# A change to a kernel

A Trainium2 kernel in raw Bass. Each change is traced through the code before it is run; then its result is given, and at the end why.

## The inputs

From the reference program:

~~~python
D_MODEL = 1024
BATCH = 1
SEQ = 256
DEPTH = 2
N_A_LAYERS = DEPTH // 2
N_B_LAYERS = DEPTH - N_A_LAYERS
RMS_EPS = 1e-6
RET_HEADS = D_MODEL // 256
RET_QK_DIM = D_MODEL // RET_HEADS
RET_V_DIM = 2 * D_MODEL // RET_HEADS
RET_IN_WIDTH = 6 * D_MODEL
RET_CHUNK = 128
RET_ROT_BASE = 10000.0
GN_EPS = 1e-6
ATT_HEADS = 16
ATT_HEAD_DIM = D_MODEL // ATT_HEADS
DIL_GROUPS = ((128, 1), (512, 4), (2048, 16))
N_GROUPS = 3
ATT_BLOCK = 128
ROPE_THETA = 500000.0
ROPE_DIMS = ATT_HEAD_DIM // 4
Q_WIDTH = N_GROUPS * ATT_HEADS * ATT_HEAD_DIM
D_FF = 2816
CONV_WIDTH = 3
MEM_LEN = 256
EPS = 1e-6
GLA_HEADS = 4
GLA_DV = 96
GLA_DK = 48
GLA_QK = GLA_HEADS * GLA_DK
GLA_WIDTH = GLA_HEADS * GLA_DV
GLA_GATE_RANK = 16
GLA_TAU = 16.0
GLA_CHUNK = 64
CONV_WIDTH_2 = 256
CONV_K = 3
MLA_HEADS = 6
MLA_NOPE = 64
MLA_ROPE = 32
MLA_V = 64
MLA_Q_RANK = 256
MLA_KV_RANK = 256
MLA_WIDTH = MLA_HEADS * MLA_V
ROPE_BASE = 10000.0
Q_BLOCK = 128
D_MIX = GLA_WIDTH + CONV_WIDTH_2 + MLA_WIDTH
def setup_inputs(seed=0):
    out = dict(first_inputs(seed))
    for name, value in second_inputs(seed + 1).items():
        if name != "x":
            out[name + "_2"] = value
    return out
def setup_inputs(seed=0):
    import zlib
    import numpy as np
    out = dict(_drawn_inputs(seed))
    spreads = {}
    factors = {'kv_norm': 3.264,
     'norm_ffn_post': 2.89,
     'ffn_conv_b': 2.833,
     'norm_mix_2': 4.492,
     'gla_b_gate_2': 44.078,
     'gla_norm_2': 64.0,
     'mla_q_norm_2': 8.0,
     'mla_kv_norm_2': 8.0,
     'norm_xattn_2': 29.041,
     'norm_mem_2': 27.652,
     'norm_final_2': 7.945}
    for name, (base, spread) in spreads.items():
        noise = np.random.default_rng([zlib.crc32(name.encode()), seed]).standard_normal(out[name].shape)
        drawn = base * np.exp(spread * noise) if base else spread * noise
        out[name] = __import__('jax').numpy.asarray(drawn.astype(out[name].dtype))
    for name, factor in factors.items():
        out[name] = (out[name] * factor).astype(out[name].dtype)
    return out
~~~

## The kernel

This version passes the check below. Parts that the changes do not touch are left out, as marked.

~~~python
from contextlib import ExitStack
import numpy as np
import concourse.bass as bass
from concourse import mybir
ALU = mybir.AluOpType
ACT = mybir.ActivationFunctionType
F32 = mybir.dt.float32
F32R = mybir.dt.float32r
I32 = mybir.dt.int32
AX_X = mybir.AxisListType.X
P = 128
SEQ = 256
NT = SEQ // P
D = 1024
KD = D // P
DEPTH = 2
RET_HEADS, RET_QK, RET_V = 4, 256, 512
RET_KT = RET_HEADS * RET_V // P
ATT_HEADS, ATT_HD, GROUPS = 16, 64, ((128, 1), (512, 4), (2048, 16))
# ... lines 20 to 22 left out
ORDER = (0, 2, 1)
# ... lines 24 to 26 left out
DIL_W = sum(DIL_KEYS)
# ... lines 28 to 34 left out
GLA_H, GLA_DK, GLA_DV, GLA_C, GLA_RANK, GLA_TAU = 4, 48, 96, 64, 16, 16.0
GQK, GV = GLA_H * GLA_DK, GLA_H * GLA_DV
NCHUNK = SEQ // GLA_C
CONV = 256
MLA_H, NOPE, MROPE, MV = 6, 64, 32, 64
MQK = NOPE + MROPE
MLA_W = MLA_H * MV
RANK = 256
# ... lines 43 to 45 left out
MIX_TILES = (0, 1, 2, 5, 6, 7, 3, 4)
# ... lines 47 to 101 left out
        step = 2 if kind == "out" else KD if len(cols) * KD == CW else 4
# ... lines 103 to 107 left out
COLS = {}
# ... lines 109 to 145 left out
    after = (same & (tok[:, None] > tok[None, :])).astype(f)
# ... lines 147 to 149 left out
def hybrid_stack(nc, x_in, wstream, cols_d, rows_in, gate_in, mem_in, pos_in, ident_d, ret_in, dil_in, sec_in, out):
    chunks, starts, _ = chunk_plan()
# ... lines 152 to 154 left out
    with ctx:
# ... lines 156 to 165 left out
        ahi, alo = ahl[:, :, 0, :], ahl[:, :, 1, :]
        bhi = sb("bhi", [P, 2 * KD, SEQ], F32R)
        blo = sb("blo", [P, 2 * KD, SEQ], F32R)
# ... lines 169 to 173 left out
        rope_c = sb("rope_c", [P, NT, MLA_H, MROPE])
        rope_s = sb("rope_s", [P, NT, MLA_H, MROPE])
        stat = sb("stat", [P, 96])
        posi = sb("posi", [P, NT], I32)
        rstd_row = sb("rstd_row", [P, SEQ])
        arena = sb("arena", [P, 13344])
        sq_sum, rstd, var_eps, half = stat[:, 0:8], stat[:, 8:16], stat[:, 16:24], stat[:, 24:32]
        mx, nmx, den, rden = stat[:, 32:34], stat[:, 34:36], stat[:, 36:38], stat[:, 38:40]
# ... lines 182 to 187 stand in the diff
        q_scale, q_nscale = stat[:, 84:86], stat[:, 86:88]
        x_var, ffn_eps = stat[:, 88:90], stat[:, 90:92]
        warm, warm_v = stat[:, 76:77], stat[:, 77:78]
        last_mx, last_nmx, last_den = stat[:, 58:60], stat[:, 92:94], stat[:, 94:96]
        mem_sq, mem_rstd = stat[:, 72:74], stat[:, 74:76]
        pair = ctx.enter_context(nc.psum_tensor("pair", [P, 2, 2, 512], F32))
        bank = ctx.enter_context(nc.psum_tensor("bank", [P, 4, 512], F32))
# ... lines 195 to 230 left out
        m_sgg, m_sgm, m_kr = cut(0, NT, GV), cut(768, NT, MLA_W), cut(1536, NT, MROPE)
        m_gqk, m_gv = cut(1600, NT, 400), cut(2400, NT, GV)
# ... lines 233 to 241 left out
        g_st = cut(8160, 3, GV)
        g_qT, g_kT = cut(9696, GLA_H, SEQ), cut(10720, GLA_H, SEQ)
        g_A = cut(11744, 2 * GLA_H, P)
# ... lines 245 to 248 left out
        ocat = xn[:, :, 0:768]
        causal = tables[:, 0:384]
        upto, after = tables[:, 384:512], tables[:, 512:640]
# ... lines 252 to 273 left out
        drained_a = [sem(f"drained_by_act{i}") for i in range(2)]
        drained_v = [sem(f"drained_by_dve{i}") for i in range(2)]
# ... lines 276 to 291 left out
        max_ready, exp_done, p_turned = sem("max_ready"), sem("exp_done"), sem("p_turned")
        pt_act, pt_dve, head_done = sem("pt_by_act"), sem("pt_by_dve"), sem("head_done")
# ... lines 294 to 297 left out
        gla_pe, gla_act, gla_dve = sem("gla_pe"), sem("gla_act"), sem("gla_dve")
        conv_act, conv_pool, conv_hi = sem("conv_act"), sem("conv_pool"), sem("conv_hi")
# ... lines 300 to 315 left out
            def next_block(self, reader):
                p = self.block % 2
                before = dict(self.by[p])
                self.block += 1
                self.by[p][reader] += 1
                return p, self.by[p][reader], before
        def part_count(c, at):
            return sum(len(ps) - 1 for ps in FIRST_PARTS[:c]) + FIRST_PARTS[c].index(at) + 1
        def mla_at(l):
            return ATT_HEADS + l * (MLA_H + MEM_H)
# ... lines 326 to 340 left out
        def _(sp):
# ... lines 342 to 372 left out
        def _(pool):
# ... lines 374 to 433 left out
            pool.wait_ge(max_ready, ATT_HEADS)
# ... lines 435 to 440 left out
            for h in range(MLA_H):
# ... lines 442 to 444 left out
                    pool.tensor_copy(rope_s[:, :, h, s], turns).then_inc(rope_tab, 1)
            scale_gates(1, 2 * ROPE_AT + 3 + MLA_H, FF_TILES - 1)
            post_rsqrt(raw_eps)
            for l in range(DEPTH):
                x_rsqrt()
                rsqrt(ssq_ready, w.up("ssq", 2 * NT), sq_sum[:, 0:2 * NT], rstd[:, 0:2 * NT], 1.0 / RANK)
                rsqrt(var_ready, w.up("var"), sq_sum[:, 0:NT * GLA_H], rstd[:, 0:NT * GLA_H], 1.0 / GLA_DV)
                pool.wait_ge(max_ready, mla_at(l) + 4)
                cw = COLS["conv_w_2"] + l * 6
                pool.tensor_tensor(c_u, c_u, rstd_sq.unsqueeze(1).to_broadcast([P, 2, SEQ]), ALU.mult).then_inc(conv_pool, 1)
                pool.wait_ge(conv_pool, w.up("conv"))
                for f in range(2):
                    pool.tensor_scalar(c_o[:, f, :], c_u[:, f, :], cols[:, cw + f * 3 + 2:cw + f * 3 + 3], None, ALU.mult).then_inc(conv_pool, 1)
                    for i, sh in ((1, 1), (0, 2)):
                        pool.wait_ge(conv_pool, w.up("conv"))
# ... lines 460 to 470 left out
                if l + 1 < DEPTH:
                    pool.wait_ge(head_done, (l + 1) * MLA_H)
# ... lines 473 to 478 left out
        def _(pe):
# ... lines 480 to 484 left out
            def begin_block(reader):
                p, _, before = w.next_block(reader)
                if before["a"]:
                    pe.wait_ge(drained_a[p], before["a"])
                if before["v"]:
                    pe.wait_ge(drained_v[p], before["v"])
                return p
# ... lines 492 to 495 left out
            def tokens(reader, hi, lo, k0=0, lhs_ready=None, between=(), tile=in_order):
                p = begin_block(reader)
                name, layer, cs, ks = chunks[w.chunk]
                wd = len(cs)
                left = (KD if len(ks) == 4 else len(ks))
                k = 0
                between = list(between)
                while k < left:
                    c = w.chunk
                    pe.wait_ge(lo_ready, c + 1)
                    slot = c % RING
                    for s in range(len(ks)):
                        if lhs_ready is not None and s % 2 == 0:
                            lhs_ready(k, k + 2)
                        sl = slice(s * wd, (s + 1) * wd)
                        for t in range(NT):
                            mm = product(pair[:, p, t, 0:wd], tile(hi[:, k0 + k, :], t), tile(lo[:, k0 + k, :], t),
                                         whi[:, slot, sl], wlo[:, slot, sl], k == 0, k == left - 1)
                        k += 1
                        if s == len(ks) - 1:
                            mm.then_inc(chunk_used, 1)
                        if s % 2 and between:
                            between.pop(0)()
                    w.chunk += 1
            def features(reader, hi, lo, k0=0, lhs_ready=None, between=()):
                p = begin_block(reader)
                between = list(between)
                for k in range(0, KD, 4):
                    c = w.chunk
                    if c >= len(FIRST_PARTS):
                        pe.wait_ge(lo_ready, c + 1)
                    slot = c % RING
                    for s in range(4):
                        if c < len(FIRST_PARTS) and s * 512 in FIRST_PARTS[c]:
                            pe.wait_ge(part_lo, part_count(c, s * 512))
                        if lhs_ready is not None and s % 2 == 0:
                            lhs_ready(k + s, k + s + 2)
                        for f in range(4):
                            sl = slice(s * 512 + f * P, s * 512 + (f + 1) * P)
                            kk = k0 + k + s
                            mm = product(pair[:, p, f // 2, (f % 2) * SEQ:(f % 2 + 1) * SEQ],
                                         whi[:, slot, sl], wlo[:, slot, sl], hi[:, kk, :], lo[:, kk, :],
                                         k + s == 0 and f % 2 == 0, k + s == KD - 1)
                        if s == 3:
                            mm.then_inc(chunk_used, 1)
                        if s % 2 and between:
                            between.pop(0)()
                    w.chunk += 1
            def up_tile(lhs_ready=None, between=(), merged=True):
                p = begin_block("v")
                between = list(between)
# ... lines 547 to 549 left out
                for k in range(KD):
                    if lhs_ready is not None and k % 2 == 0:
                        lhs_ready(k, k + 2)
                    both = ahl[:, k, :, :].rearrange("p c s -> p (c s)")
                    for f in range(2):
                        sl = slice((2 * k + f) * P, (2 * k + f + 1) * P)
                        if not merged:
                            mm = product(pair[:, p, f, 0:SEQ], whi[:, slot, sl], wlo[:, slot, sl], ahi[:, k, :], alo[:, k, :], k == 0, k == KD - 1)
                            continue
                        pe.matmul(pair[:, p, f, :], whi[:, slot, sl], both, start=k == 0, stop=k == KD - 1, skip_group_check=True)
                        mm = pe.matmul(pair[:, p, f, SEQ:2 * SEQ], wlo[:, slot, sl], ahi[:, k, :], start=False, stop=k == KD - 1, skip_group_check=True)
                    if k == KD - 1:
                        mm.then_inc(chunk_used, 1)
# ... lines 563 to 569 stand in the diff
                slot = c % RING
                if into is None:
                    into = [bank[:, 2 * t:2 * t + 2, :] for t in range(NT)]
# ... lines 573 to 579 stand in the diff
                    sl = slice(s * D + nb * 512, s * D + (nb + 1) * 512)
                    tk = slice(t * P, (t + 1) * P)
                    mm = product(into[t][:, nb, :], hi[:, k, tk], lo[:, k, tk], whi[:, slot, sl],
                                 wlo[:, slot, sl], first and s == 0, last and s == len(tiles) - 1)
                    if last and i in (len(todo) // 2 - 1, 3 * len(todo) // 4 - 1):
                        mm.then_inc(half_summed, 1)
                    if i == len(todo) - 1:
                        mm.then_inc(chunk_used, 1)
                    if (i + 1) % 4 == 0 and between:
# ... lines 589 to 598 stand in the diff
            def nothing():
                pass
            def turn(src, ks, dst):
                for i, k in enumerate(ks):
                    for t in range(NT):
                        o = dst[:, (i * NT + t) * P:(i * NT + t + 1) * P]
                        mm = pe.transpose(o, src[:, t, k * P:(k + 1) * P], ident[:, :])
                mm.then_inc(turned, 1)
# ... lines 607 to 622 left out
            def next_pair():
                p = w.block % 2
                if w.by[p]["a"]:
                    pe.wait_ge(drained_a[p], w.by[p]["a"])
                if w.by[p]["v"]:
                    pe.wait_ge(drained_v[p], w.by[p]["v"])
# ... lines 629 to 714 left out
            into = summed_in_pairs()
            base = w.at("turn") - 2 * (RET_HEADS - 1)
            last = RET_HEADS - 1
# ... lines 718 to 722 left out
            def ffn(l):
                ready = turn_rows(added, ((14, 5, 7) if l else (15, 6, 7)))
                base = w.at("gv")
                for j in range(UPS + 1):
# ... lines 727 to 731 left out
                    if j:
                        i = j - 1
                        to_model(bhi, blo, (2 * (i % 4), 2 * (i % 4) + 1), i == 0, i == UPS - 1,
                                 tile_ready=lambda s: pe.wait_ge(gv_lo, base + 2 * i + s + 1))
# ... lines 736 to 778 left out
            def dil_mix(b):
# ... lines 780 to 785 left out
                todo = [(0, kt, kt, range(NT)) for kt in range(NT)] + [(g, NT + a, qt, (qt,)) for a, g in enumerate(ORDER[1:]) for qt in range(NT)]
                for a, (g, at, kt, qts) in enumerate(todo):
                    for h in range(2):
# ... lines 789 to 791 left out
                        mm = pe.matmul(out_t, v[:, kt, i * ATT_HD:(i + 1) * ATT_HD], pt, start=a == 0, stop=a == len(todo) - 1,
                                       skip_group_check=True)
# ... lines 794 to 821 left out
            into = summed_in_pairs()
# ... lines 823 to 831 left out
            for l in range(DEPTH):
# ... lines 833 to 851 left out
                ga, gd = 7 * l, 14 * l
                def gla_rank():
# ... lines 854 to 856 left out
                    mm.then_inc(gla_pe, 1)
                def gla_logits():
                    pe.wait_ge(gla_act, ga + 1)
# ... lines 860 to 862 left out
                    mm.then_inc(gla_pe, 1)
                def gla_sums():
                    pe.wait_ge(gla_dve, gd + 2)
# ... lines 866 to 868 left out
                    for h in range(GLA_H):
                        for i, c in enumerate((1, 2)):
                            rows = slice((c % 2) * GLA_C, (c % 2 + 1) * GLA_C)
                            mm = pe.matmul(bank[0:GLA_DK, 3 - i, h:h + 1], g_la[rows, c // 2, h * GLA_DK:(h + 1) * GLA_DK],
                                           ones[rows, :], start=True, stop=True)
                    mm.then_inc(gla_pe, 1)
                def gla_turn():
                    pe.wait_ge(gla_act, ga + 5)
                    pe.wait_ge(gla_dve, gd + 5)
                    for s, src in enumerate((g_E1, g_E2)):
                        for h in range(GLA_H):
                            for t in range(NT):
                                at = ((h % 2) * NT + t) * P
                                mm = pe.transpose(bank[0:GLA_DK, 2 * s + h // 2, at:at + P],
                                                  src[:, t, h * GLA_DK:(h + 1) * GLA_DK], ident[:, :])
                    mm.then_inc(gla_pe, 1)
                def gla_scores():
                    pe.wait_ge(gla_act, ga + 6)
                    pe.wait_ge(gla_dve, gd + 6)
                    for h in range(GLA_H):
                        for t in range(NT):
                            i = h * NT + t
# ... lines 891 to 922 stand in the diff
                            mm = pe.transpose(bank[0:MQK, 0, (s * NT + t) * P:(s * NT + t + 1) * P], src[:, t, h, :], ident[:, :])
# ... lines 924 to 935 stand in the diff
                    mm.then_inc(p_turned, 1)
                def mla_mix(h):
                    pe.wait_ge(pt_act, mla_at(l) + h + 1)
                    if h:
                        pe.wait_ge(head_done, l * MLA_H + h)
                    vs = slice(h * MV, (h + 1) * MV)
                    pe.matmul(bank[:, 3, 0:MV], m_pt[h % 2][:, 0:P], m_v[:, 0, vs], start=True, stop=True)
# ... lines 943 to 949 stand in the diff
                gv_done = drained("a")
                gla_logits()
                pe.wait_ge(turned_lo, cn_turned)
                for u in range(2):
                    tokens("a", bhi, blo, k0=0)
                for u in range(2):
# ... lines 956 to 980 stand in the diff
                ready = ready[0]
                p_q = begin_block("a")
                q_done = drained("a")
# ... lines 984 to 1010 left out
                for half in range(2):
                    for i in range(2):
                        c = w.chunk + i
                        pe.wait_ge(lo_ready, c + 1)
                        for s in range(4):
# ... lines 1016 to 1018 left out
                            for f in range(2):
                                sl = slice(s * 512 + (2 * half + f) * P, s * 512 + (2 * half + f + 1) * P)
# ... lines 1021 to 1046 left out
                into = summed_in_pairs()
# ... lines 1048 to 1065 left out
        def _(act):
# ... lines 1067 to 1091 left out
            def passed():
                w.chunk += 1
                act.wait_ge(chunk_used, w.chunk)
            def catch_up():
                split_hi(w.chunk - 1)
# ... lines 1097 to 1104 left out
            def post_squares(in_pairs=False):
                first, last = (pair[:, w.next_block("v")[0], :, :] if in_pairs else bank[:, 2 * t:2 * t + 2, :] for t in range(NT))
# ... lines 1107 to 1125 left out
            def read_block(dst, cs=None, func=ACT.Copy, scale=None):
                p, n, _ = w.next_block("a")
                wd = 512 if cs is None else cs
                if scale is None:
                    ins = act.activation(dst, pair[:, p, :, 0:wd], func)
                else:
                    for t in range(NT):
                        ins = act.activation(dst[:, t, :], pair[:, p, t, 0:wd], func, scale=scale[:, t:t + 1])
                ins.then_inc(drained_a[p], 1)
# ... lines 1135 to 1268 left out
            def dil_exp(b, h):
# ... lines 1270 to 1272 left out
                for qt, sl in enumerate((slice(0, DIL_W), slice(DIL_W, 2 * DIL_W))):
                    act.activation(d_p[n % 2][:, sl], d_p[n % 2][:, sl], ACT.Exp, bias=shift[:, qt:qt + 1],
                                   scale=ATT_HD ** -0.5, accum_out=total[:, qt:qt + 1]).then_inc(exp_done, 1)
# ... lines 1276 to 1320 left out
            def summed(t):
                if t == 1:
                    w.chunk += 1
                p, n, _ = w.next_block("v")
                act.wait_ge(drained_v[p], n)
            for l in range(DEPTH):
# ... lines 1327 to 1332 left out
                p, n, _ = w.next_block("a")
# ... lines 1334 to 1340 left out
                p, n, _ = w.next_block("v")
                for s in range(2):
                    for t in range(NT):
                        i = s * NT + t
                        sl = slice(s * RANK, (s + 1) * RANK)
# ... lines 1346 to 1360 left out
                for u in range(2):
# ... lines 1362 to 1367 left out
                    else:
                        act.wait_ge(gla_act, 7 * l + 2)
                        act.activation(g_e, g_e, ACT.Ln, bias=1.0).then_inc(gla_act, 1)
                        catch_up()
                passed()
                p, n, _ = w.next_block("a")
                kv = pair[:, p, :, 0:3 * P].rearrange("p t (h d) -> p t h d", h=3)
                for t in range(NT):
                    act.activation(m_k[:, t, 0:3, 0:NOPE], kv[:, t, :, 0:NOPE], ACT.Copy).then_inc(act_step, 1)
                for t in range(NT):
                    ins = act.activation(m_v[:, t, 0:3 * MV].rearrange("p (h d) -> p h d", h=3), kv[:, t, :, NOPE:P], ACT.Copy)
                    ins.then_inc(drained_a[p] if t == NT - 1 else act_step, 1)
# ... lines 1380 to 1382 left out
                act.wait_ge(gla_pe, 7 * l + 3)
                b0 = bank[:, 0, 0:2 * GQK].rearrange("p (t d) -> p t d", t=NT)
                b1 = bank[:, 1, 0:2 * GQK].rearrange("p (t d) -> p t d", t=NT)
                act.activation(g_E1, b0, ACT.Exp, scale=1.0 / GLA_TAU).then_inc(act_step, 1)
                act.activation(g_E2, b0, ACT.Exp, scale=-1.0 / GLA_TAU).then_inc(act_step, 1)
                act.activation(g_E3, b1, ACT.Exp, scale=1.0 / GLA_TAU).then_inc(gla_act, 1)
                act.activation(dec[:, 0:GLA_H], bank[0:GLA_DK, 3, 0:GLA_H], ACT.Exp, scale=1.0 / GLA_TAU).then_inc(act_step, 1)
                act.activation(dec[:, GLA_H:], bank[0:GLA_DK, 2, 0:GLA_H], ACT.Exp, scale=1.0 / GLA_TAU).then_inc(gla_act, 1)
                catch_up()
                passed()
                act.wait_ge(gla_pe, 7 * l + 4)
                act.activation(g_qT[0:GLA_DK].rearrange("p h s -> p (h s)"),
                               bank[0:GLA_DK, 0:2, :].rearrange("p a b -> p (a b)"), ACT.Copy).then_inc(gla_act, 1)
                catch_up()
                passed()
                p, n, _ = w.next_block("a")
                for t in range(NT):
                    act.activation(m_kr[:, t, :], pair[:, p, t, 0:MROPE], ACT.Copy, scale=x_rstd[:, t:t + 1]).then_inc(act_step, 1)
                for t in range(NT):
                    ins = act.activation(m_sgm[:, t, :], pair[:, p, t, MROPE:MROPE + MLA_W], ACT.Silu, scale=x_rstd[:, t:t + 1])
# ... lines 1403 to 1416 stand in the diff
                        act.wait_ge(qk_turned, 3 * PAIRS + l * MLA_H + g + 1)
                        act.activation(m_t[g % 2][0:MQK, :], bank[0:MQK, 0, :], ACT.Copy).then_inc(qk_out, 1)
                    if 0 <= g - 1 < MLA_H:
                        h = g - 1
                        act.wait_ge(max_ready, mla_at(l) + h + 1)
                        for qt, sl in enumerate((slice(0, P), slice(P, 384))):
                            act.activation(m_p[h % 2][:, sl], m_p[h % 2][:, sl], ACT.Exp, bias=nmx[:, qt:qt + 1],
                                           scale=MQK ** -0.5, accum_out=den[:, qt:qt + 1]).then_inc(exp_done, 1)
                def mix_out(g):
                    tiles, gains = mix_tiles[g]
                    act.wait_ge(turned, w.up("turn"))
                    for i in range(2):
                        ins = act.activation(bhi[:, tiles[i], :], bank[:, g, i * SEQ:(i + 1) * SEQ], ACT.Copy,
                                             scale=1.0 if gains[i] is None else cols[:, gains[i]:gains[i] + 1])
                    ins.then_inc(turned_hi, 1)
# ... lines 1432 to 1455 stand in the diff
                act.activation(bhi[:, 3:5, :], c_o, ACT.Copy).then_inc(conv_hi, 1)
                used(KD // 2 - 1)
                row_square(0, summed)
                split_hi(w.chunk)
                row_square(1, summed)
                rows_out([(ahi, 0)], [COLS["norm_xattn_2"] + l * KD])
                passed()
                p, n, _ = w.next_block("a")
                act.activation(e_v[:, :, 0:2 * MEM_HD], pair[:, p, :, 0:2 * MEM_HD], ACT.Copy).then_inc(drained_a[p], 1)
                catch_up()
                p, n, _ = w.next_block("a")
                e_q = e_qT.rearrange("p (a b) m -> p a (b m)", a=2)
                w.up("x_rstd", NT)
                act.wait_ge(q_half, l + 1)
                act.activation(e_q[:, 0, :], pair[:, p, 0, :], ACT.Copy).then_inc(qh_out, 1)
                def mem_exp(h):
                    n = eb_pt(l) + h
                    act.wait_ge(max_ready, n + 1)
                    if h >= 2:
                        act.wait_ge(p_turned, n - 1)
                    for t in range(NT):
                        act.activation(e_p[h % 2][:, t, :], bank[:, h % 2, t * MEM_LEN:(t + 1) * MEM_LEN], ACT.Exp,
                                       bias=nmx[:, t:t + 1], scale=q_scale[:, t:t + 1], accum_out=den[:, t:t + 1]).then_inc(exp_done, 1)
                def mem_pt(h):
                    act.wait_ge(p_turned, eb_pt(l) + h + 1)
                    act.activation(e_pt[h % 2].rearrange("p a b -> p (a b)"), bank[:, 2, :], ACT.Copy).then_inc(pt_act, 1)
                def mem_head(h):
                    act.wait_ge(mixed, mix_base(l) + h + 1)
                    act.activation(bhi[:, h, :], bank[:, mix_bank(h), 0:SEQ], ACT.Copy).then_inc(gv_hi, 1)
# ... lines 1485 to 1499 left out
                p, n, _ = w.next_block("a")
# ... lines 1501 to 1516 left out
        def _(dve):
# ... lines 1518 to 1531 left out
            def passed():
                w.chunk += 1
                dve.wait_ge(chunk_used, w.chunk)
            def catch_up():
                split_lo(w.chunk - 1)
            def step(ins):
                ins.then_inc(dve_step, 1)
                dve.wait_ge(dve_step, w.up("step"))
# ... lines 1540 to 1553 left out
            def add_post(in_pairs=False):
# ... lines 1555 to 1559 left out
                for t in range(NT):
                    if in_pairs:
                        p, n, _ = w.next_block("v")
# ... lines 1563 to 1585 left out
            def add_product():
                xh = x[:, :, :].rearrange("p t (n c) -> p t n c", n=2)
                p, n, _ = w.next_block("v")
                dve.wait_ge(half_summed, w.up("half"))
                dve.tensor_tensor(xh[:, 0, :, :], xh[:, 0, :, :], pair[:, p, :, :], ALU.add).then_inc(drained_v[p], 1)
                p, n, _ = w.next_block("v")
# ... lines 1592 to 1815 left out
            def dil_weigh(b, h):
# ... lines 1817 to 1821 left out
                for t in range(NT):
                    sl = slice(t * DIL_W, (t + 1) * DIL_W)
# ... lines 1824 to 1832 left out
            for b in range(PAIRS):
# ... lines 1834 to 1838 left out
                p, n, _ = w.next_block("a")
# ... lines 1840 to 1856 left out
                p, n, _ = w.next_block("a")
# ... lines 1858 to 1876 left out
            for l in range(DEPTH):
# ... lines 1878 to 1887 left out
                p, n, _ = w.next_block("v")
                w.up("ssq", 2 * NT)
                dve.wait_ge(rstd_ready, w.up("rstd"))
                for s in range(2):
                    for t in range(NT):
                        i = s * NT + t
                        sl = slice(s * RANK, (s + 1) * RANK)
# ... lines 1895 to 1906 left out
                gd = 14 * l
                ga = 7 * l
# ... lines 1909 to 1923 left out
                p, n, _ = w.next_block("v")
# ... lines 1925 to 1927 left out
                for t in range(NT):
                    ins = dve.tensor_copy(m_v[:, t, 3 * MV:6 * MV].rearrange("p (h d) -> p h d", h=3), kv[:, t, :, NOPE:P])
                    ins.then_inc(drained_v[p] if t == NT - 1 else dve_step, 1)
                w.up("step")
                dve.wait_ge(gla_act, ga + 4)
                gq, gk = m_gqk[:, :, 0:GQK], m_gqk[:, :, GQK:2 * GQK]
                dve.scalar_tensor_tensor(g_E1, gq, GLA_DK ** -0.5, g_E1, ALU.mult, ALU.mult).then_inc(gla_dve, 1)
                dve.tensor_tensor(g_E2, gk, g_E2, ALU.mult).then_inc(gla_dve, 1)
                dve.tensor_tensor(g_E3, gk, g_E3, ALU.mult).then_inc(gla_dve, 1)
                catch_up()
                h2 = MROPE // 2
                dve.wait_ge(rope_tab, 4 * MLA_H)
                for b in p_q:
                    dve.wait_ge(drained_a[b[0]], b[1])
                for t in range(NT):
                    qc = m_t[t][:, 0:192].rearrange("p (h d) -> p h d", h=MLA_H)
                    qs = m_t[t][:, 192:384].rearrange("p (h d) -> p h d", h=MLA_H)
# ... lines 1945 to 1951 left out
                dve.wait_ge(gla_pe, 7 * l + 4)
                dve.tensor_copy(g_kT[0:GLA_DK].rearrange("p h s -> p (h s)"),
                                bank[0:GLA_DK, 2:4, :].rearrange("p a b -> p (a b)")).then_inc(gla_dve, 1)
                catch_up()
                passed()
                p_kr = w.next_block("a")
                dve.wait_ge(gla_pe, 7 * l + 5)
# ... lines 1959 to 1969 stand in the diff
                                                       bank[K, bk, hs], ALU.mult, ALU.add)
                        if h < GLA_H - 1:
                            ins.then_inc(dve_step, 1)
                        else:
# ... lines 1974 to 1980 stand in the diff
                dve.tensor_tensor(ks, m_kr, rope_s[:, :, 0, :], ALU.mult).then_inc(dve_step, 1)
                dve.wait_ge(dve_step, w.up("step", 2))
                dve.tensor_tensor(m_kr[:, :, 0:h2], kc[:, :, 0:h2], ks[:, :, h2:], ALU.subtract).then_inc(dve_step, 1)
                dve.tensor_tensor(m_kr[:, :, h2:], kc[:, :, h2:], ks[:, :, 0:h2], ALU.add).then_inc(dve_step, 1)
                dve.wait_ge(dve_step, w.up("step", 2))
                for t in range(NT):
                    dve.tensor_copy(m_k[:, t, :, NOPE:MQK], m_kr[:, t, :].unsqueeze(1).to_broadcast([P, MLA_H, MROPE])).then_inc(roped, 1)
# ... lines 1988 to 1990 left out
                p_sgg, n_sgg = (w.block - 1) % 2, w.by[(w.block - 1) % 2]["a"]
                def gla_norm():
                    dve.wait_ge(gla_act, ga + 7)
                    go = ocat[:, :, 0:GV]
                    step(dve.tensor_tensor(g_sq, go, go, ALU.mult))
                    for t in range(NT):
                        ins = dve.tensor_reduce(sq_sum[:, t * GLA_H:(t + 1) * GLA_H], g_sq[:, t, :].rearrange("p (h d) -> p h d", h=GLA_H), AX_X, ALU.add)
                        ins.then_inc(gla_dve if t == 0 else var_ready, 1)
                def gla_gate():
                    go = ocat[:, :, 0:GV]
                    dve.wait_ge(rstd_ready, w.up("rstd"))
                    for t in range(NT):
                        got = go[:, t, :].rearrange("p (h d) -> p h d", h=GLA_H)
                        dve.tensor_tensor(got, got, rstd[:, t * GLA_H:(t + 1) * GLA_H].unsqueeze(2).to_broadcast([P, GLA_H, GLA_DV]), ALU.mult).then_inc(gla_dve, 1)
# ... lines 2005 to 2029 stand in the diff
                    for i in range(2):
                        ins = low_half(blo[:, tiles[i], :], bank[:, g, i * SEQ:(i + 1) * SEQ], bhi[:, tiles[i], :], gains[i])
# ... lines 2032 to 2063 stand in the diff
                passed()
                add_product()
                split_lo(w.chunk - 2)
                rows_out([(ahi, alo, 0)], [COLS["norm_xattn_2"] + l * KD])
# ... lines 2068 to 2075 left out
                def mem_max(h):
# ... lines 2077 to 2080 left out
                    dve.tensor_tensor(nmx, mx, q_nscale, ALU.mult).then_inc(max_ready, 1)
                def mem_head(h):
                    dve.wait_ge(gv_hi, w.up("gv"))
                    dve.tensor_tensor(blo[:, h, :], bank[:, mix_bank(h), 0:SEQ], bhi[:, h, :].bitcast(F32), ALU.subtract).then_inc(gv_lo, 1)
                dve.wait_ge(x_rstd_ready, NT * (6 + 2 * l))
                dve.tensor_scalar(q_scale, x_rstd, MEM_HD ** -0.5, None, ALU.mult).then_inc(dve_step, 1)
                w.up("step")
                step(dve.tensor_scalar(q_nscale, x_rstd, -(MEM_HD ** -0.5), None, ALU.mult))
                def mem_weigh(h, then=None):
# ... lines 2090 to 2095 left out
                    for t in range(NT):
                        dve.tensor_scalar(e_p[h % 2][:, t, :], e_p[h % 2][:, t, :], rden[:, t:t + 1], None, ALU.mult).then_inc(p_scaled, 1)
# ... lines 2098 to 2157 left out
~~~

## The check

Each version is built for the chip and then run in the instruction-level simulator with its race detector on. The run must end, and the outputs must be finite and agree with the reference within bounds. A version can fail by a data race, a semaphore race, a deadlock, NaN or inf, wrong values, a read of memory that it has not written, or a refusal by the build. The simulator fills memory that was never written with NaN and refuses most reads of bytes that still belong to an earlier tile.

## Change 1, to the kernel above

~~~diff
--- before.py
+++ after.py
@@ -182,6 +182,7 @@
         bn6 = stat[:, 40:52].rearrange("p (t c) -> p t c", t=NT)
         mv = stat[:, 52:56].rearrange("p (t c) -> p t c", t=NT)
         posf = stat[:, 56:58]
+        head_rden = [rden, stat[:, 94:96]]
         dec = stat[0:GLA_DK, 60:68]
         ones = stat[:, 70:71]
         x_sq, x_rstd, ph_rstd = stat[:, 78:80], stat[:, 80:82], stat[:, 82:84]
@@ -563,7 +564,7 @@
                     if k % 2 and between:
                         between.pop(0)()
                 w.chunk += 1
-            def to_model(hi, lo, tiles, first, last, into=None, between=(), tile_ready=None):
+            def to_model(hi, lo, tiles, first, last, into=None, between=(), tile_ready=None, second_free=None):
                 between = list(between)
                 c = w.chunk
                 pe.wait_ge(lo_ready, c + 1)
@@ -573,7 +574,12 @@
                 todo = [(s, nb, t) for s in range(len(tiles)) for nb in range(2) for t in range(NT)]
                 if last:
                     todo.sort(key=lambda i: (i[2], i[2] * i[1]))
+                if second_free is not None:
+                    todo.sort(key=lambda i: i[2])
                 for i, (s, nb, t) in enumerate(todo):
+                    if second_free is not None and i == len(todo) // 2:
+                        for free in second_free:
+                            pe.wait_ge(*free)
                     if tile_ready is not None and nb == 0 and t == 0:
                         tile_ready(s)
                     k = tiles[s]
@@ -589,10 +595,14 @@
                         between.pop(0)()
                 w.chunk += 1
             sums_read = []
-            def summed_in_pairs():
+            def summed_in_pairs(second_free=None):
                 into, sums_read[:] = [], []
                 for t in range(NT):
-                    p = begin_block("v")
+                    if t and second_free is not None:
+                        p, _, earlier = w.next_block("v")
+                        second_free += [(reader[p], earlier[by]) for reader, by in ((drained_a, "a"), (drained_v, "v")) if earlier[by]]
+                    else:
+                        p = begin_block("v")
                     into.append(pair[:, p, :, :])
                     sums_read.append((drained_v[p], w.by[p]["v"]))
                 return into
@@ -891,32 +901,34 @@
                             mm = pe.matmul(bank[:, i // 4, (i % 4) * P:(i % 4 + 1) * P], g_kT[0:GLA_DK, h, t * P:(t + 1) * P],
                                            g_qT[0:GLA_DK, h, t * P:(t + 1) * P], start=True, stop=True)
                     mm.then_inc(gla_pe, 1)
+                def gla_states():
                     pe.wait_ge(*gv_done)
                     for c in range(NCHUNK - 1):
                         if c == 2:
-                            pe.wait_ge(gla_dve, gd + 7)
+                            pe.wait_ge(gla_dve, gd + 8)
                         rows = slice((c % 2) * GLA_C, (c % 2 + 1) * GLA_C)
                         for h in range(GLA_H):
-                            mm = pe.matmul(bank[0:GLA_DK, (2, 3, 0)[c], h * GLA_DV:(h + 1) * GLA_DV],
+                            mm = pe.matmul(bank[0:GLA_DK, (2, 3, 1)[c], h * GLA_DV:(h + 1) * GLA_DV],
                                            g_E3[rows, c // 2, h * GLA_DK:(h + 1) * GLA_DK],
                                            m_gv[rows, c // 2, h * GLA_DV:(h + 1) * GLA_DV], start=True, stop=True)
                     mm.then_inc(gla_pe, 1)
-                def gla_outputs():
-                    pe.wait_ge(gla_dve, gd + 11)
-                    for t in range(NT):
-                        for h in range(GLA_H):
-                            o = bank[:, 1 + t, h * GLA_DV:(h + 1) * GLA_DV]
-                            mm = pe.matmul(o, g_A[:, h * NT + t, :], m_gv[:, t, h * GLA_DV:(h + 1) * GLA_DV],
-                                           start=True, stop=True, skip_group_check=True)
-                            for c in (2 * t, 2 * t + 1):
-                                if c:
-                                    r0 = (c % 2) * GLA_C
-                                    mm = pe.matmul(o[r0:r0 + GLA_C, :], g_qT[0:GLA_DK, h, c * GLA_C:(c + 1) * GLA_C],
-                                                   g_st[0:GLA_DK, c - 1, h * GLA_DV:(h + 1) * GLA_DV],
-                                                   start=False, stop=True, skip_group_check=True)
-                    mm.then_inc(gla_pe, 1)
+                def gla_outputs(t):
+                    pe.wait_ge(gla_dve, gd + 9 + 2 * t)
+                    for h in range(GLA_H):
+                        o = bank[:, 2 + t, h * GLA_DV:(h + 1) * GLA_DV]
+                        mm = pe.matmul(o, g_A[:, h * NT + t, :], m_gv[:, t, h * GLA_DV:(h + 1) * GLA_DV],
+                                       start=True, stop=True, skip_group_check=True)
+                        for c in (2 * t, 2 * t + 1):
+                            if c:
+                                r0 = (c % 2) * GLA_C
+                                mm = pe.matmul(o[r0:r0 + GLA_C, :], g_qT[0:GLA_DK, h, c * GLA_C:(c + 1) * GLA_C],
+                                               g_st[0:GLA_DK, c - 1, h * GLA_DV:(h + 1) * GLA_DV],
+                                               start=False, stop=True, skip_group_check=True)
+                    if t == NT - 1:
+                        mm.then_inc(gla_pe, 1)
                 def mla_turn(h):
                     if h == 0:
+                        pe.wait_ge(gla_dve, gd + 7)
                         pe.wait_ge(roped, 4 * PAIRS + 4 * (l + 1))
                     for s, src in enumerate((m_q, m_k)):
                         for t in range(NT):
@@ -924,12 +936,16 @@
                     mm.then_inc(qk_turned, 1)
                 def mla_scores(h):
                     if h == 0:
-                        pe.wait_ge(gla_act, ga + 7)
+                        pe.wait_ge(gla_dve, gd + 11)
+                    else:
+                        pe.wait_ge(max_ready, mla_at(l) + h)
                     pe.wait_ge(qk_out, 3 * PAIRS + l * MLA_H + h + 1)
                     mt = m_t[h % 2]
                     pe.matmul(bank[:, 1, 0:P], mt[0:MQK, 0:P], mt[0:MQK, SEQ:SEQ + P], start=True, stop=True)
                     pe.matmul(bank[:, 1, P:P + SEQ], mt[0:MQK, P:SEQ], mt[0:MQK, SEQ:2 * SEQ], start=True, stop=True).then_inc(scored, 1)
                 def mla_pturn(h):
+                    if h == 0:
+                        pe.wait_ge(gla_act, ga + 7)
                     pe.wait_ge(exp_done, 2 * (mla_at(l) + h + 1))
                     for a in range(3):
                         mm = pe.transpose(bank[:, 2, a * P:(a + 1) * P], m_p[h % 2][:, a * P:(a + 1) * P], ident[:, :])
@@ -943,7 +959,7 @@
                     pe.matmul(bank[:, 3, MV:2 * MV], m_pt[h % 2][:, P:2 * P], m_v[:, 0, vs], start=True, stop=False)
                     pe.matmul(bank[:, 3, MV:2 * MV], m_pt[h % 2][:, 2 * P:3 * P], m_v[:, 1, vs], start=False, stop=True).then_inc(mixed, 1)
                 def mla(g):
-                    for step, lag in ((mla_mix, 3), (mla_pturn, 2), (mla_scores, 1), (mla_turn, 0)):
+                    for step, lag in ((mla_mix, 4), (mla_pturn, 3), (mla_scores, 1), (mla_turn, 0)):
                         if 0 <= g - lag < MLA_H:
                             step(g - lag)
                 tokens("a", ahi, alo, between=[nothing, gla_rank])
@@ -956,25 +972,27 @@
                     tokens("av"[u], bhi, blo, k0=5)
                 gla_sums()
                 tokens("a", ahi, alo, between=[nothing, gla_turn, nothing, gla_scores])
-                tokens("a", ahi, alo, between=[nothing, gla_outputs])
-                mla(0)
-                features("v", ahi, alo, between=[lambda g=g: mla(g) for g in range(1, 5)])
+                tokens("a", ahi, alo, between=[gla_states, nothing, lambda: (mla(0), gla_outputs(0)), lambda: (gla_outputs(1), mla(1))])
+                features("v", ahi, alo, between=[lambda g=g: mla(g) for g in range(2, 6)])
                 def gla_out():
                     pe.wait_ge(z_ready, RET_HEADS + l + 1)
                     turn(ocat, (0, 1), bank[:, 0, :])
-                features("v", ahi, alo, between=[lambda: mla(5), lambda: mla(6), lambda: (mla(7), gla_out()), lambda: mla(8)])
-                pe.wait_ge(head_done, (l + 1) * MLA_H)
-                turn(ocat, (2, 3), bank[:, 1, :])
-                turn(ocat, (4, 5), bank[:, 2, :])
+                features("v", ahi, alo, between=[lambda: mla(6), lambda: mla(7), lambda: (mla(8), gla_out()), lambda: mla(9)])
+                def mla_out():
+                    pe.wait_ge(head_done, (l + 1) * MLA_H)
+                    turn(ocat, (2, 3), bank[:, 1, :])
+                    turn(ocat, (4, 5), bank[:, 2, :])
                 at = w.at("turn")
                 w.up("turn", 3)
-                into = summed_in_pairs()
+                second_free = []
+                into = summed_in_pairs(second_free)
                 for i, k in enumerate(range(0, KD, 2)):
                     if i < 3:
                         pe.wait_ge(turned_lo, at + i + 1)
                     else:
                         pe.wait_ge(conv_lo, l + 1)
-                    to_model(bhi, blo, MIX_TILES[k:k + 2], k == 0, k == KD - 2, into)
+                    to_model(bhi, blo, MIX_TILES[k:k + 2], k == 0, k == KD - 2, into, between=() if k else [mla_out],
+                             second_free=None if k else second_free)
                 ready = []
                 tokens("a", bhi, blo, k0=KD, between=[nothing, lambda: ready.append(turn_rows(summed))])
                 w.up("x_rstd", NT)
@@ -1403,14 +1421,10 @@
                 ins.then_inc(drained_a[p], 1)
                 catch_up()
                 passed()
-                act.wait_ge(gla_pe, 7 * l + 7)
-                act.activation(ocat[:, :, 0:GV], bank[:, 1:3, 0:GV], ACT.Copy).then_inc(gla_act, 1)
-                catch_up()
-                passed()
-                read_block(m_sgg, GV, ACT.Silu, scale=x_rstd)
+                catch_up()
                 def mla(g):
-                    if 0 <= g - 2 < MLA_H:
-                        h = g - 2
+                    if 0 <= g - 3 < MLA_H:
+                        h = g - 3
                         act.wait_ge(p_turned, mla_at(l) + h + 1)
                         act.activation(m_pt[h % 2], bank[:, 2, 0:384], ACT.Copy).then_inc(pt_act, 1)
                     if g < MLA_H:
@@ -1432,24 +1446,28 @@
                 gcol = COLS["gla_norm_2"] + l * 3
                 mix_tiles = (((0, 1), (gcol, gcol + 1)), ((2, 5), (gcol + 2, None)), ((6, 7), (None, None)))
                 mla(0)
+                passed()
+                read_block(m_sgg, GV, ACT.Silu, scale=x_rstd)
+                act.wait_ge(gla_pe, 7 * l + 7)
+                act.activation(ocat[:, :, 0:GV], bank[:, 2:4, 0:GV], ACT.Copy).then_inc(gla_act, 1)
                 act.activation(warm, ones, ACT.Exp).then_inc(act_step, 1)
-                for g in range(1, 9, 2):
+                mla(1)
+                catch_up()
+                for g in range(2, 10, 2):
                     mla(g)
-                    if g == 1:
-                        catch_up()
-                    if g == 7:
+                    if g == 8:
                         mix_out(0)
                     passed()
-                    if g == 3:
+                    if g == 4:
                         p, n, _ = w.next_block("v")
                         act.activation(c_c, pair[:, p, :, 0:SEQ], ACT.Copy).then_inc(conv_act, 1)
                     mla(g + 1)
-                    if g < 7:
+                    if g < 8:
                         catch_up()
                 p, n, _ = w.next_block("v")
+                catch_up()
                 mix_out(1)
                 mix_out(2)
-                catch_up()
                 act.wait_ge(drained_v[p], n)
                 act.activation(c_g, c_g, ACT.Silu).then_inc(gate_ready, 1)
                 act.wait_ge(conv_pool, CONV_STEPS * (l + 1))
@@ -1959,11 +1977,12 @@
                 for b in range(2):
                     dve.tensor_tensor(g_A[:, 4 * b:4 * b + 4, :], bank[:, b, :].rearrange("p (a c) -> p a c", a=4),
                                       upto.unsqueeze(1).to_broadcast([P, 4, P]), ALU.mult).then_inc(gla_dve, 1)
+                catch_up()
                 dve.wait_ge(gla_pe, 7 * l + 6)
                 K = slice(0, GLA_DK)
                 dve.tensor_copy(g_st[K, 0, :], bank[K, 2, 0:GV]).then_inc(gla_dve, 1)
                 dve.wait_ge(gla_dve, gd + 9)
-                for c, bk in ((1, 3), (2, 0)):
+                for c, bk in ((1, 3), (2, 1)):
                     for h in range(GLA_H):
                         hs = slice(h * GLA_DV, (h + 1) * GLA_DV)
                         ins = dve.scalar_tensor_tensor(g_st[K, c, hs], g_st[K, c - 1, hs], dec[:, (c - 1) * GLA_H + h:(c - 1) * GLA_H + h + 1],
@@ -1974,7 +1993,6 @@
                             ins.then_inc(gla_dve, 1)
                     dve.wait_ge(dve_step, w.up("step", GLA_H - 1))
                     dve.wait_ge(gla_dve, gd + 9 + c)
-                catch_up()
                 dve.wait_ge(drained_a[p_kr[0]], p_kr[1])
                 kc, ks = m_t[0][:, 0:64].rearrange("p (t d) -> p t d", t=NT), m_t[0][:, 64:128].rearrange("p (t d) -> p t d", t=NT)
                 dve.tensor_tensor(kc, m_kr, rope_c[:, :, 0, :], ALU.mult).then_inc(dve_step, 1)
@@ -2005,25 +2023,27 @@
                     dve.wait_ge(gla_dve, gd + 14)
                     dve.wait_ge(drained_a[p_sgg], n_sgg)
                     dve.tensor_tensor(go, go, m_sgg, ALU.mult).then_inc(z_ready, 1)
-                def mla(g):
-                    if 0 <= g - 3 < MLA_H:
-                        h = g - 3
+                def mla_out(g):
+                    if 0 <= g - 4 < MLA_H:
+                        h = g - 4
                         dve.wait_ge(mixed, RET_HEADS + l * (MLA_H + MEM_H) + h + 1)
                         for t in range(NT):
                             sl = slice(h * MV, (h + 1) * MV)
                             ins = dve.scalar_tensor_tensor(ocat[:, t, GV + h * MV:GV + (h + 1) * MV], bank[:, 3, t * MV:(t + 1) * MV],
-                                                           rden[:, t:t + 1], m_sgm[:, t, sl], ALU.mult, ALU.mult)
+                                                           head_rden[h % 2][:, t:t + 1], m_sgm[:, t, sl], ALU.mult, ALU.mult)
                             ins.then_inc(head_done if t == NT - 1 else dve_step, 1)
                         dve.wait_ge(dve_step, w.up("step"))
+                def mla(g):
                     if 0 <= g - 2 < MLA_H:
                         dve.wait_ge(exp_done, 2 * (mla_at(l) + g - 1))
-                        if g - 3 >= 0:
-                            dve.wait_ge(head_done, l * MLA_H + g - 2)
-                        step(dve.reciprocal(rden, den))
+                        if g - 4 >= 0:
+                            dve.wait_ge(head_done, l * MLA_H + g - 4)
+                        step(dve.reciprocal(head_rden[g % 2], den))
                     if 0 <= g - 1 < MLA_H:
                         h = g - 1
                         softmax_max(bank[:, 1, :], causal, m_p[h % 2], ((False, 0, slice(0, P), slice(0, P)), (False, 1, slice(P, 384), slice(P, 384))),
                                     MQK ** -0.5, mla_at(l) + h, mla_at(l) + h - 1 if h >= 2 else 0)
+                    mla_out(g)
                 def mix_out(g):
                     tiles, gains = mix_tiles[g]
                     dve.wait_ge(turned_hi, w.up("turn"))
@@ -2032,32 +2052,33 @@
                     ins.then_inc(turned_lo, 1)
                 gcol = COLS["gla_norm_2"] + l * 3
                 mix_tiles = (((0, 1), (gcol, gcol + 1)), ((2, 5), (gcol + 2, None)), ((6, 7), (None, None)))
-                for g in range(1, 9, 2):
+                mla(1)
+                for g in range(2, 10, 2):
                     mla(g)
-                    if g == 1:
+                    if g == 2:
                         gla_norm()
                         catch_up()
-                    if g == 3:
+                    if g == 4:
                         gla_gate()
-                    if g == 7:
+                    if g == 8:
                         mix_out(0)
                     passed()
-                    if g != 3:
+                    if g != 4:
                         mla(g + 1)
-                    if g == 3:
+                    if g == 4:
                         p, n, _ = w.next_block("v")
                         dve.wait_ge(conv_act, l + 1)
                         dve.tensor_tensor(c_u, c_c, pair[:, p, :, SEQ:2 * SEQ], ALU.mult).then_inc(drained_v[p], 1)
                         mla(g + 1)
-                    if g < 7:
+                    if g < 8:
                         catch_up()
                 p, n, _ = w.next_block("v")
                 dve.wait_ge(spread_out, w.up("spread"))
                 dve.tensor_tensor(c_bg.rearrange("p f (h s) -> p (f h) s", h=2), pair[:, p, :, :].rearrange("p f (h s) -> p (f h) s", h=2),
                                   rstd_row[:, :].unsqueeze(1).to_broadcast([P, 4, SEQ]), ALU.mult).then_inc(drained_v[p], 1)
+                catch_up()
                 mix_out(1)
                 mix_out(2)
-                catch_up()
                 dve.wait_ge(conv_hi, l + 1)
                 dve.tensor_tensor(blo[:, 3:5, :], c_o, bhi[:, 3:5, :].bitcast(F32), ALU.subtract).then_inc(conv_lo, 1)
                 used(KD // 2 - 2)
~~~

### Trace

1. Hunks in diff order.
 - Stat names: `head_rden = [rden, stat[:, 94:96]]`.
 - `to_model` gains `second_free`: todo sorted by t, and waits before the second half.
 - `summed_in_pairs(second_free)`: the second pair's drain waits are collected instead of issued.
 - PE gla: `gla_states` is split from `gla_scores`. The third state moves from bank 0 to bank 1. `gla_outputs(t)` writes banks 2 and 3.
 - PE mla: `mla_turn(0)` waits gd+7. `mla_scores` waits gd+11 or max_ready. `mla_pturn(0)` waits ga+7. Lags become 4, 3, 1, 0.
 - PE schedule: mla(0) and mla(1) move into the m_sgg block, mla(2..9) into the two feature blocks, and the last two turns into the first `to_model`.
 - ACT: `ocat` is copied from bank 2:4, m_pt at lag 3, loop over g = 2..9.
 - DVE: catch_up moves before the states and the third state is read from bank 1. `mla_out` lags 4, `head_rden[...]` replaces `rden`, and the loop is shifted.

2. Stat columns. `last_den` is also `stat[:, 94:96]`. Its users are left out, so overlap in time cannot be seen. Within the mla code, `den` (36:38) and `rden` (38:40) are disjoint from 94:96.

3. gla counters. gla_pe: rank 1, logits 2, sums 3, turn 4, scores 5, states 6, outputs 7. That is still seven per layer, since `gla_outputs` increments only at `t == NT - 1`. gla_dve: E1..E3 reach gd+5, g_kT gd+6, g_A gd+7 (bank 0) and gd+8 (bank 1), states gd+9, gd+10, gd+11. Constants 7*l and 14*l stay right.

4. Does a state overwrite a bank still being read? Banks 2 and 3 were read by the g_kT copy, and `gla_scores` waits gd+6 first. Bank 1 for c = 2 waits gd+8, after g_A's second read. Output t = 0 goes to bank 2 after gd+9, the copy out of bank 2. Output t = 1 goes to bank 3 after gd+11, past the c = 1 read. g_st[0] serves c = 1, and g_st[1], g_st[2] serve c = 2, 3. These close on those waits.

5. mla banks.
 - Bank 0: `mla_turn(0)` waits gd+7; turn(g) follows scores(g-1), which waits `qk_out` of head g-1.
 - Bank 1: scores(0) waits gd+11, and scores(h) waits max_ready for head h-1.
 - Bank 2: pturn(0) waits ga+7, the ocat copy; pturn(g-3) follows mix(g-4), which waits pt_act for head g-4.
 - Bank 3: mix(0) follows pturn(0), and mix(h) waits `head_done, l * MLA_H + h`.
 No bank conflict appears; the Trainium skill (PSUM) states that matmuls complete in program order, which these chains use.

6. Is there a cycle? Call the m_sgg chunks b and b+1, if its four pops fall two to a chunk.
 - In b PE issues gla_states. DVE forms the states and ropes m_k; ACT catches up and waits for qk_turned.
 - In b+1 PE issues turn(0) and outputs(0), whose waits gd+9 and roped are met before DVE reaches its loop. Then come outputs(1), scores(0) and turn(1).
 - ACT mla(0) supplies qk_out for scores(0) before it waits for b+1.
 - Middle trip, g = 4: PE does mix(0), pturn(1), scores(3), turn(4). DVE mla(4) waits exp of head 2, given by ACT mla(3); takes max of head 3 from scores(3); then waits mixed for head 0.
 - PE mla(5) needs head_done 1, which DVE mla(4) gives.
 - Last trip, g = 9: mix(5), and DVE finishes head 5.
 No wait closes a loop. RING and lines 1988 to 1990 are left out. ACT's catch-ups remain one per passed chunk.

7. `to_model` with `mla_out` inside. Eight todo items; after i = 3 the list pops `mla_out`, which waits head_done for all six heads, already in flight. At i = 4 PE waits the second pair's drains. DVE drains that feature block and catches up before mix_out(1), so the ordering is live. Each (nb, t) still gets its s = 0 item first, so the start flag is right.

8. Softmax scratch. nmx: DVE mla(g) waits exp_done of head g-2 before max of head g-1 rewrites it. den: the reciprocal of head g-2 is stepped before max_ready for head g-1 lets ACT overwrite den. Both close. m_p[h%2] is reused after pturn(h-2), which PE issues before scores(h); the wait inside softmax_max is left out, but its argument mla_at+h-1 agrees.

9. The reciprocals: does two-deep `head_rden` hold each value until used? Writer: `step(dve.reciprocal(head_rden[g % 2], den))` for head g-2. Reader: `head_rden[h % 2]` with h = g-4, in `mla_out(g)`, called last in `mla(g)`. By hand on DVE:
 - g = 2: 1/den of head 0 into head_rden[0]; no output.
 - g = 3: head 1 into head_rden[1]; no output.
 - g = 4: waits `head_done >= l*6 + 0`, already true. 1/den of head 2 goes into head_rden[0]. Then max of head 3. Then mla_out(4), h = 0, reads head_rden[0], now head 2's.
 - g = 5: head 3 replaces head 1, then head 1's output uses head 3's.
 - g = 6 and 7: heads 2 and 3 are weighed by the values of heads 4 and 5.
 - g = 8 and 9: no reciprocal (g-2 is 6, 7), so heads 4 and 5 get their own.
 The wait `head_done >= l*MLA_H + g - 4` covers only heads up to g-5, while slot g%2 still owes head g-4. The removed code had the output block ahead of the reciprocal in mla(g); the new code puts it after.

10. Would this be seen as a race? Reciprocal and reader are both on DVE and `step` waits on dve_step, so the accesses are ordered. The values are finite, as every den is a positive sum. Heads 0 to 3 of both layers are scaled by other heads' softmax sums, which differ by row and head beyond row 0, where each sum is 1. ocat columns GV to GV + 4*MV carry the error into the mix and the output.

11. Remaining: arena offsets of m_p, m_pt and g_sq are left out, so earlier writes there cannot be judged. The fault in step 9 is certain on every schedule, is ordered and finite, and no earlier stop was found. The forecast is wrong values, from head_rden[g % 2] being rewritten just before head g-4 reads it.

Verdict before the run: it gives wrong values (chance of passing: 4 in 100).

### Result

The version failed with a data race.

~~~text
RaceCondition: Single-core race (core 0)
WRITE(arena) without proper synchronization with prior op READ(arena) which is Pool instruction #136, but this WRITE is only synchronized with Pool instructions through #134.
Prior Instruction I-555 :  PL TensorScalarPtr wait:S[conv_pool]>=1 out=[dt.float32@arena_set+8800:[[13344, 128], [1, 256]]] in=[dt.float32@arena_set+8288:[[13344, 128], [1, 256]], dt.float32@cols_set+296:[[306, 128], [1, 1]]] op0=AluOpType.mult reverse0=False op1=AluOpType.bypass reverse1=False apply_transpose=False is_tensor_scalar_addr=False is_scalar_tensor_tensor=False is_tensor_tensor_scan=False negate_second_output=False  update:S[conv_pool]++1
Current Instruction I-12328 : DVE TensorTensor wait:S[conv_act]>=1 out=[dt.float32@arena_set+8288:[[13344, 128], [1, 512]]] in=[dt.float32@arena_set+7776:[[13344, 128], [1, 512]], dt.float32@pair_set+256:[[2048, 128], [512, 2], [1, 256]]] op=AluOpType.mult  update:S[drained_by_dve0]++1
~~~

## Trying a fix

DVE I-12328, waiting conv_act >= 1, is layer 0's write of c_u. Pool I-555, instruction #136, reads c_u for c_o; the write is ordered only after Pool #134. That read was meant to follow the write. Pool's only guard is `pool.wait_ge(max_ready, mla_at(l) + 4)`, head 3's maximum. Before the change, DVE wrote c_u after `mla(3)` and published head 3 in `mla(4)`. The shifted loop publishes head 3 in `mla(4)`, then writes c_u, so Pool can start early. Head 4, published by `mla(5)`, follows the write, so the count becomes 5. Separately, step 9's `head_rden` overwrite remains: `mla_out(g)` must precede the reciprocal, which needs `head_done` through head g-4. Reordering needs no third pair of stat columns.

~~~diff
--- before.py
+++ after.py
@@ -451,5 +451,5 @@
                 rsqrt(ssq_ready, w.up("ssq", 2 * NT), sq_sum[:, 0:2 * NT], rstd[:, 0:2 * NT], 1.0 / RANK)
                 rsqrt(var_ready, w.up("var"), sq_sum[:, 0:NT * GLA_H], rstd[:, 0:NT * GLA_H], 1.0 / GLA_DV)
-                pool.wait_ge(max_ready, mla_at(l) + 4)
+                pool.wait_ge(max_ready, mla_at(l) + 5)
                 cw = COLS["conv_w_2"] + l * 6
                 pool.tensor_tensor(c_u, c_u, rstd_sq.unsqueeze(1).to_broadcast([P, 2, SEQ]), ALU.mult).then_inc(conv_pool, 1)
@@ -2035,8 +2035,9 @@
                         dve.wait_ge(dve_step, w.up("step"))
                 def mla(g):
+                    mla_out(g)
                     if 0 <= g - 2 < MLA_H:
                         dve.wait_ge(exp_done, 2 * (mla_at(l) + g - 1))
                         if g - 4 >= 0:
-                            dve.wait_ge(head_done, l * MLA_H + g - 4)
+                            dve.wait_ge(head_done, l * MLA_H + g - 3)
                         step(dve.reciprocal(head_rden[g % 2], den))
                     if 0 <= g - 1 < MLA_H:
@@ -2044,5 +2045,4 @@
                         softmax_max(bank[:, 1, :], causal, m_p[h % 2], ((False, 0, slice(0, P), slice(0, P)), (False, 1, slice(P, 384), slice(P, 384))),
                                     MQK ** -0.5, mla_at(l) + h, mla_at(l) + h - 1 if h >= 2 else 0)
-                    mla_out(g)
                 def mix_out(g):
                     tiles, gains = mix_tiles[g]
~~~

Count 5 comes from a DVE instruction after the c_u write, so Pool starts behind it. Each output now reads its own reciprocal before the slot is rewritten. PE begins `mla(g)` with the mix of head g-4, needing only ACT and DVE work from `mla(g-1)`, so the earlier output adds no cycle. Remaining risks are the left-out users of `last_den` on the shared columns and arena overlaps beyond the first stop; neither appears likely. Chance of passing: 85 in 100.

The patched version passed the check.

The run confirms that both patched places pass together; neither was tested alone, nor the version run on a chip. Together they cure both faults. The early maximum is given up: `mla_out(g)` waits `mixed` before head g-1's maximum, though lag 4 stays. The printed lines show no further place to mend.

## Why change 1 failed

The rule comes from the code: a count orders Pool behind the `c_u` write only if the increment that reaches it comes from the write itself or is ordered after the write.

The second fault has its own rule: a reciprocal slot may be rewritten only once the output that reads it is done. With two slots, head g-2 needs head g-4 finished, which is `head_done` at `l * MLA_H + g - 3`. The removed code kept this with one slot by placing the output first.

A chip could be harmed: Pool and DVE are independent engines, and without a semaphore Pool could convolve old bytes (not run).

The trace in hindsight. No step visited Pool's `pool.wait_ge(max_ready, mla_at(l) + 4)`, although the diff moves both the `c_u` write and the maxima that it counts. Step 8 treated `max_ready` as a matter between DVE and ACT, and step 6 ran g = 4 without the `c_u` write. Step 11's "no earlier stop was found" therefore rested on an incomplete search, and its forecast of wrong values missed the race that stopped the run.

Listing every waiter on `max_ready`, with the place of each write that it stands for, would have shown it.

Step 9 stands on recount: heads 0 to 3 are affected. The first run stopped on the race, so those wrong values were not seen.

To carry over. When a software pipeline's loop index is shifted, list every engine that waits on a counter the loop raises, including engines the diff does not touch. Check that each constant still falls after the write or read it stands for.
